# A change to a kernel

A Trainium2 kernel in raw Bass. Each change is traced through the code before it is run; then its result is given, and at the end why.

## The inputs

From the reference program:

~~~python
D_MODEL = 1024
BATCH = 1
SEQ = 256
DEPTH = 2
N_MIXERS = 2
N_CONV_LAYERS = (DEPTH + 1) // 2
N_ATTN_LAYERS = DEPTH // 2
D_FF = 2816
CONV_WIDTH = 3
HEAD_DIM = 64
N_HEADS = D_MODEL // HEAD_DIM
DILATION_GROUPS = ((128, 1), (512, 4), (2048, 16))
N_GROUPS = len(DILATION_GROUPS)
BLOCK = 128
N_BUCKETS = 32
MAX_EXACT = N_BUCKETS // 2
MAX_DISTANCE = 2048
RMS_EPS = 1e-6
NEG_INF = -1e30
DEPTH_2 = 1
RET_HEADS = 4
RET_DK = 128
RET_DV = D_MODEL // RET_HEADS
GDN_HEADS = 4
GDN_DK = 128
GDN_DV = D_MODEL // GDN_HEADS
CHUNK = 64
CONV_K = 4
N_GROUPS_2 = 4
EXPERTS_PER_GROUP = 4
TOP_K = 2
D_FF_EXPERT = 512
ROPE_BASE = 10000.0
NORM_EPS = 1e-6
L2_EPS = 1e-6
N_MOD = 6
RET_QK = RET_HEADS * RET_DK
RET_V = RET_HEADS * RET_DV
GDN_QK = GDN_HEADS * GDN_DK
GDN_V = GDN_HEADS * GDN_DV
IN_WIDTHS = (RET_QK, RET_QK, RET_V, RET_V, GDN_QK, GDN_QK, GDN_V, GDN_V, GDN_HEADS, GDN_HEADS, D_MODEL, D_MODEL)
D_IN = sum(IN_WIDTHS)
F32 = jnp.float32
_drawn_inputs = setup_inputs
def setup_inputs(seed=0):
    out = dict(first_inputs(seed))
    for name, value in second_inputs(seed + 1).items():
        if name != "x":
            out[name + "_2"] = value
    return out
def setup_inputs(seed=0):
    import zlib
    import numpy as np
    out = dict(_drawn_inputs(seed))
    spreads = {}
    factors = {'attn_q_gain': 7.848,
     'attn_k_gain': 7.566,
     'mod_b_2': 4.138,
     'norm_mix_w_2': 8.0,
     'gdn_a_log_2': 4.455,
     'gdn_dt_bias_2': 3.543,
     'gdn_norm_w_2': 8.0,
     'norm_ffn_w_2': 8.0,
     'b_group_2': 8.0,
     'b_router_2': 33.427}
    for name, (base, spread) in spreads.items():
        noise = np.random.default_rng([zlib.crc32(name.encode()), seed]).standard_normal(out[name].shape)
        drawn = base * np.exp(spread * noise) if base else spread * noise
        out[name] = jnp.asarray(drawn.astype(out[name].dtype))
    for name, factor in factors.items():
        out[name] = (out[name] * factor).astype(out[name].dtype)
    return out
~~~

## The kernel

This version passes the check below. Parts that the changes do not touch are left out, as marked.

~~~python
from contextlib import ExitStack
import numpy as np
import concourse.bass as bass
from concourse import mybir
F32 = mybir.dt.float32
F32R = mybir.dt.float32r
U32 = mybir.dt.uint32
ALU = mybir.AluOpType
ACT = mybir.ActivationFunctionType
AX_X = mybir.AxisListType.X
P = 128
T = 256
TT = T // P
D = 1024
KT = D // P
# ... lines 16 to 18 left out
EXPERTS, D_EXP = 16, 512
# ... lines 20 to 37 left out
U0 = {}
_at = 0
for _name, _n in (("ffn0", U_FFN), ("conv", U_CONV), ("conv_out", U_OUT), ("ffn1", U_FFN), ("ffn2", U_FFN),
                  ("att", U_ATT), ("att_out", U_OUT), ("ffn3", U_FFN), ("mix", U_MIX), ("mix_out", U_OUT),
                  ("moe", 3 * N_MOE)):
    U0[_name] = _at
# ... lines 44 to 46 left out
for _name, _n in (("ffn1", 16), ("mix", 16), ("ffn2", 16), ("conv", 24), ("nmix2", 8), ("nffn2", 8), ("c", 8),
# ... lines 48 to 67 left out
def build(nc, a, out):
    with ExitStack() as ctx:
        sems = {}
        ORDER = {
            "start_pool": (("eps_set", 1), ("ones_set", 1), ("zero_set", 1), ("gd_pad", 2), ("gx_zeroed", 2), ("back_ready", 2)),
            "start_scalar": (("first_hi", 1), ("cs_ready", 1)),
            "start_vector": (("first_lo", 1), ("bias_masked", 1)),
            "mix_scalar": (("wab_hi", 1), ("gab_sb", 1), ("gd_abs", 1), ("gd_exp", 2), ("gd_beta", 1), ("gd_tok0", 2), ("gd_sq", 2), ("gd_rms", 1), ("gd_egc", 2),
                           ("gd_decay", 2), ("gd_qkT", 4), ("gd_vtok0", 2), ("gd_at_copy", 2), ("ret_qkT", 4), ("gd_w_copy", 1),
                           ("gd_u_copy0", 2), ("gd_s_copy", 2), ("ret_ss0", 4), ("go_ss0", 4), ("ret_rms0", 1), ("go_rms0", 1),
                           ("ret_ss1", 4), ("go_ss1", 4), ("ret_rms1", 1), ("go_rms1", 1)),
            "mix_vector": (("wab_lo", 1), ("gd_x", 2), ("gd_small", 17), ("gd_ldb", 1), ("gd_tok1", 2), ("gd_ss", 2), ("gd_rstd", 2), ("gd_l2", 2),
                           ("gd_gc_copy", 2), ("gd_gld", 1), ("gd_rel", 8), ("gd_mask", 2), ("gd_a", 8), ("gd_off0", 2), ("gd_vtok1", 2),
                           ("gd_off1", 2), ("gd_u_copy1", 2), ("ret_dec0", 4), ("ret_dec1", 4), ("gd_vnew", 2), ("ret_rstd0", 1),
                           ("ret_y0", 4), ("go_rstd0", 1), ("go_y0", 4), ("ret_rstd1", 1), ("ret_y1", 4), ("go_rstd1", 1), ("go_y1", 4)),
            "mix_tensor": (("gab_T", 1), ("gab_mm", 1), ("gd_turned", 2), ("gd_gc", 1), ("gd_gb", 2), ("gd_qk_turned", 1), ("gd_vt0", 1), ("gd_kk", 2), ("gd_qk", 2),
                           ("gd_vt1", 1), ("gd_at", 2), ("ret_turned", 2), ("gd_w", 1), ("ret_score0", 2), ("gd_u", 2), ("ret_score1", 2),
                           ("gd_s", 1), ("gd_out0", 1), ("ret_out0", 1), ("gd_ws", 1), ("gd_out1", 1), ("ret_out1", 1)),
            "landed_a": (("bias_tile0", 256), ("gathered0", 64)),
            "landed_b": (("bias_tile1", 256), ("gathered1", 64)),
            "landed_c": (("wab_in", 16), ("gathered2", 64)),
# ... lines 89 to 105 left out
        def S(name):
            name = COUNTER.get(name, name)
            if name not in sems:
                sems[name] = ctx.enter_context(nc.semaphore(name))
            return sems[name]
# ... lines 111 to 136 left out
        def ffn_memory(sc, tag):
# ... lines 138 to 140 left out
            m["silu"] = [sb(f"{tag}_silu{i}", [P, 512], F32, sc) for i in range(2)]
# ... lines 142 to 189 left out
        with ExitStack() as sc:
# ... lines 191 to 209 left out
            sm = sb("sm", [P, 40, 8], F32, sc)
            wab = sb("wab", [P, KT, 8], F32, sc)
            wab_hi = sb("wab_hi", [P, KT, 8], F32R, sc)
            wab_lo = sb("wab_lo", [P, KT, 8], F32R, sc)
# ... lines 214 to 270 left out
            before = sb("before", [P, TT, EXPERTS], F32, sc)
# ... lines 272 to 307 left out
        def round_ahead(act, first, units=(0, 1)):
            for u in (first + i for i in units):
                round_unit(act, u)
                done.add(("a", u))
        def split_ahead(dve, first, units=(0, 1)):
            for u in (first + i for i in units):
                split_unit(dve, u)
                done.add(("s", u))
        def round_unit(act, u):
            if ("a", u) in done:
                return
            act.wait_ge(S(f"raw_loaded{u % RAW}"), 32 * (u // RAW + 1))
            if u >= SPLIT:
                act.wait_ge(S("pair_used"), u - SPLIT + 1)
            nc.scalar.activation(hi[u % SPLIT][:, :], raw[u % RAW][:, :], ACT.Copy).then_inc(S("hi_ready"), 1)
        def split_unit(dve, u):
            if ("s", u) in done:
                return
            dve.wait_ge(S("hi_ready"), u + 1)
            nc.vector.tensor_tensor(lo[u % RAW][:, :], raw[u % RAW][:, :], hi[u % SPLIT][:, :].bitcast(F32),
                                    ALU.subtract).then_inc(S("lo_ready"), 1)
        HALF = slice(0, UNIT // 2), slice(UNIT // 2, UNIT)
        def round_first_unit(act, half):
            act.wait_ge(S("raw_loaded0" if half else "first_loaded"), 32)
            nc.scalar.activation(hi[0][:, HALF[half]], raw[0][:, HALF[half]], ACT.Copy).then_inc(S("hi_ready" if half else "first_hi"), 1)
# ... lines 333 to 342 left out
        def warm(n, bank):
            for _ in range(n):
# ... lines 345 to 363 left out
        def out_pair(pe, u, parts, turn_first):
# ... lines 365 to 369 left out
            o_hi, o_lo, k0, _ = parts[0]
            out_products(u, o_hi, o_lo, k0, False, False, [(0, 1), (1, 1)]).then_inc(S("pair_used"), 1)
            o_hi, o_lo, k0, _ = parts[1]
# ... lines 373 to 408 left out
        EARLY = {"ffn0": 0, "conv": 1, "ffn1": 2, "ffn2": 3, "ffn3": 4, "mix": 5}
# ... lines 410 to 414 left out
        def early_copy_act(act, stage, tmp, t):
            for i in range(2):
                wait_early(act, stage, t, i)
                nc.scalar.activation(tmp[:, t, i, :], ps[:, 2 * t + i, 0:T], ACT.Copy).then_inc(S("early_copy"), 1)
        def early_turn_pe(pe, stage, tmp):
            pe.wait_ge(S("early_copy"), {"conv": 4, "mix": 8}[stage])
# ... lines 421 to 425 left out
        def wait_early_turned(eng, stage, i):
            eng.wait_ge(S("early_turned"), {"conv": 0, "mix": 2}[stage] + i + 1)
# ... lines 428 to 513 left out
        def border_dve(dve, n, add, scale=None, between=lambda: None):
# ... lines 515 to 528 left out
        def whole_turn_act(act):
            for k in range(KT):
                act.wait_ge(S("turned"), TURN_AT["turned", WHOLE] + 2 * (k // 2) + 2)
                nc.scalar.activation(val[:, k, :], ps[:, k // 2, (k % 2) * T:(k % 2) * T + T], ACT.Copy).then_inc(S("turned_val"), 1)
# ... lines 533 to 590 left out
        def ffn_act(act, f):
            m, last = f.mem, N_FFN - 1
            def first_silu(t):
                for ft in range(2):
                    wait_early(act, f.stage, t, ft)
                    nc.scalar.activation(m["silu"][0][:, piece(t, ft)], ps[:, 2 * t + ft, 0:P], ACT.Silu).then_inc(S("first_silu"), 1)
            def first_hi():
                act.wait_ge(S("first_turned"), f.base // N_FFN + 1)
                nc.scalar.activation(m["h_hi"][0][:, :, :].rearrange("p k t -> p (k t)"), ps[:, 5, :], ACT.Copy).then_inc(S("hid_hi"), 1)
            def lo_half(j, ft):
# ... lines 601 to 603 left out
                nc.scalar.activation(m["sum"][ft][:, :, :], ps[:, GU[ft][0]:GU[ft][1] + 1, T:2 * T], ACT.Copy).then_inc(S("gu_part"), 1)
            def silu(j):
                for ft in range(2):
                    act.wait_ge(S("gu_sum"), 2 * (f.after_prod(j) - 1) + ft + 1)
                    nc.scalar.activation(m["silu"][j % 2][:, ft * T:ft * T + T], m["sum"][ft][:, 0, :], ACT.Silu).then_inc(S("silu_ready"), 1)
            def hidden_hi(j):
# ... lines 610 to 612 left out
                nc.scalar.activation(m["h_hi"][j % 2][:, :, :].rearrange("p k t -> p (k t)"), m["prod"][j % 2][:, :],
                                     ACT.Copy).then_inc(S("hid_hi"), 1)
            round_unit(act, f.ab(1))
            first_silu(0)
            round_unit(act, f.ab(1) + 1)
            first_silu(1)
            round_unit(act, f.out(0))
            first_hi()
            for i in range(2, N_FFN):
                round_unit(act, f.ab(i))
                lo_half(i - 1, 0)
                round_unit(act, f.ab(i) + 1)
                lo_half(i - 1, 1)
                silu(i - 1)
                hidden_hi(i - 1)
                for j in f.outputs_at(i):
                    round_unit(act, f.out(j))
            round_unit(act, f.out(last - 1))
            lo_half(last, 0)
            round_unit(act, f.out(last))
            lo_half(last, 1)
            silu(last)
# ... lines 635 to 637 left out
        def ffn_dve(dve, f, mod_ring=None, mod_part=None, mod_acc=None, mod_n=0):
# ... lines 639 to 701 left out
            split_unit(dve, f.out(last))
# ... lines 703 to 707 left out
        def ffn_pe(pe, f, n, turn_second, turn_first, wait_half=None, bank_free=lambda: None, last_step=lambda: None):
            m = f.mem
            def gate_up(i, ft):
                u = f.ab(i) + ft
                if i == 1:
                    pe.wait_ge(S("first_prod"), 4 * (f.base // N_FFN) + 2 * ft + 2)
                else:
                    pe.wait_ge(S("gu_sum"), 2 * (f.after_prod(i) - 2) + ft + 1)
                pe_wait_unit(pe, u)
                w_hi, w_lo = (x.rearrange("p (k g n) -> p k g n", k=KT, g=2) for x in unit_parts(u))
                for k in range(KT):
                    for g in range(2):
                        nc.tensor.matmul(ps[:, GU[ft][g], :], w_hi[:, k, g, :], xT[:, k, :, :], start=k == 0, stop=False,
                                         skip_group_check=True)
                        last = nc.tensor.matmul(ps[:, GU[ft][g], 0:T], w_lo[:, k, g, :], xT_hi[:, k, :], start=False,
                                                stop=k == KT - 1, skip_group_check=True)
                last.then_inc(S("pair_used"), 1)
# ... lines 725 to 738 left out
            for i in range(1, N_FFN):
                for ft in range(2):
                    gate_up(i, ft)
# ... lines 742 to 747 left out
        LAST_OUT = [U0["ffn0"] + U_FFN - 1, U0["conv_out"] + U_OUT - 1, U0["ffn1"] + U_FFN - 1, U0["ffn2"] + U_FFN - 1,
                    U0["att_out"] + U_OUT - 1, U0["ffn3"] + U_FFN - 1, U0["mix_out"] + U_OUT - 1, U0["moe"] + 3 * N_MOE - 1]
# ... lines 750 to 765 left out
        F3 = Ffn("ffn3", 3, FM3, "mix", mod=3)
# ... lines 767 to 801 left out
        def gates_act(act):
            act.wait_ge(S("gate_sum"), 1)
            for c in range(4):
                nc.scalar.activation(gate_row[:, :, c * 256:c * 256 + 256], ps[:, ACC[c], :].rearrange("p (v n) -> p v n", v=2),
                                     ACT.Copy).then_inc(S("gate_row"), 1)
# ... lines 807 to 821 left out
        def out_act(act, u0):
            for m in range(U_OUT):
                round_unit(act, u0 + m)
        def out_dve(dve, u0):
            for m in range(U_OUT):
                split_unit(dve, u0 + m)
# ... lines 828 to 855 left out
        def conv_act(act):
            def copy(i):
                if i:
                    wait_used(act, U0["conv"] + 3 * i + 1)
                    act.wait_ge(S("conv_v"), i)
                else:
                    wait_early_turned(act, "conv", 1)
                nc.scalar.activation(c_sb[:, :, :].rearrange("p f t -> p (f t)"), ps[:, CB[i][1], :],
                                     ACT.Copy).then_inc(S("conv_c"), 1)
            for i in range(4):
                for part in range(3):
                    round_unit(act, U0["conv"] + 3 * i + part)
# ... lines 868 to 871 left out
                    if i and part == 1:
                        copy(i - 1)
            for m in range(U_OUT):
                round_unit(act, U0["conv_out"] + m)
                if m == 1:
                    copy(3)
            round_ahead(act, U0["ffn1"])
        def conv_dve(dve):
            nc.vector.memset(vpad[:, :, 0:2], 0.0).then_inc(S("conv_pad"), 1)
            dve.wait_ge(S("conv_pad"), 1)
            def mix(i):
# ... lines 883 to 906 left out
            for i in range(4):
                for part in range(3):
                    split_unit(dve, U0["conv"] + 3 * i + part)
                    if i and part == 1:
                        mix(i - 1)
            for m in range(U_OUT):
                split_unit(dve, U0["conv_out"] + m)
                if m == 1:
                    mix(3)
# ... lines 916 to 1056 left out
        def att_act(act, n):
            def post(ch):
                u = U0["att"] + 2 * ch
                wait_used(act, u + 1)
                g, c = ch // 6, ch % 6
                q = qk_index(ch)
                if is_qk(ch) and q >= 2:
                    act.wait_ge(S("qk_norm"), q - 1)
                for t in range(TT):
                    dst = stage[q % 2][:, t, :] if is_qk(ch) else vt[:, g, t, (c - 4) * 512:(c - 4) * 512 + 512]
                    nc.scalar.activation(dst, ps[:, 2 * (ch % 2) + t, :], ACT.Copy).then_inc(S("qkv_copy"), 1)
                if is_qk(ch):
                    act.wait_ge(S("qkv_copy"), 2 * ch + 2)
                    if q:
                        act.wait_ge(S("qk_ss"), q)
                    nc.scalar.activation(sqr[:, :, :], stage[q % 2][:, :, :], ACT.Square).then_inc(S("qk_sq"), 1)
                    act.wait_ge(S("qk_ss"), q + 1)
                    nc.scalar.activation(hrms[:, :], hss[:, :], ACT.Sqrt, bias=eps[:, 0:1], scale=1.0 / DH).then_inc(S("qk_rms"), 1)
            for ch in range(NCH):
                round_unit(act, U0["att"] + 2 * ch)
                round_unit(act, U0["att"] + 2 * ch + 1)
                if ch:
                    post(ch - 1)
# ... lines 1080 to 1087 left out
            post(NCH - 1)
            for s in range(2 * HEADS):
# ... lines 1090 to 1094 left out
                if t == 0:
# ... lines 1096 to 1098 left out
                    nc.scalar.activation(probT[0][:, :], ps[:, 5, :], ACT.Copy).then_inc(S("att_probT0"), 1)
# ... lines 1100 to 1102 left out
        def att_dve(dve, n):
# ... lines 1104 to 1128 left out
            for ch in range(NCH):
                split_unit(dve, U0["att"] + 2 * ch)
                split_unit(dve, U0["att"] + 2 * ch + 1)
# ... lines 1132 to 1194 left out
        def mix_sp(sp):
            src = a["w_in"].rearrange("o (k p) n -> p (o k) n", p=P)
            for m in range(8):
                u = U0["mix"] + m
                load_unit(sp, u, halves_k(u, src[:, :, GQKV + m * 256:GQKV + m * 256 + 256], KT))
            for c, (_, col) in enumerate(CHUNKS):
                for half in range(2):
                    u = U0["mix"] + 8 + 2 * c + half
                    load_unit(sp, u, halves_k(u, src[:, 4 * half:4 * half + 4, col:col + 512], 4))
            out_sp(sp, U0["mix_out"], a["w_out"].rearrange("o k n -> (o k) n"))
        def mix_pool(pool):
# ... lines 1206 to 1209 left out
            pool.dma_start(wab[:, :, :], a["w_in"].rearrange("o (k p) n -> p (o k) n", p=P)[:, :, GA:GA + 8]).then_inc(S("wab_in"), 16)
# ... lines 1211 to 1230 left out
        def mix_u(j):
            return U0["mix"] + 8 + j
        def chunk_half(pe, j, pair):
            c, half, u = j // 2, j % 2, mix_u(j)
# ... lines 1235 to 1251 left out
        def mix_proj_pe(pe, n, turn_second):
            early_units(pe, U0["mix"], n, turn_second)
            gates_pe(pe)
            early_turn_pe(pe, "mix", mix_tmp)
            for m in range(2, 8):
                if m >= CB2:
                    pe.wait_ge(S("gc_copy"), m - CB2 + 1)
                feat_unit(pe, U0["mix"] + m, m % CB2)
                if m == 3:
                    gab_pe(pe)
                if m == 4:
# ... lines 1263 to 1275 stand in the diff
                    gdn_at_pe(pe)
                if 6 <= j <= 11:
                    level_y_pe(pe, j - 5)
# ... lines 1279 to 1284 left out
                if j == 18:
                    ret_out_pe(pe, 1)
# ... lines 1287 to 1292 stand in the diff
                    gdn_qk_t_pe(pe)
                if 6 <= j <= 11:
# ... lines 1295 to 1307 left out
        def mix_out_pe(pe, turn_first):
# ... lines 1309 to 1315 left out
            out_pe(pe, U0["mix_out"], xT_hi, xT_lo, ready, turn_first, then)
        def gab_pe(pe):
            pe.wait_ge(S("wab_lo"), AT["wab_lo"] + 1)
            for k in range(KT):
                last = product(ps[0:8, 6, 0:T], wab_hi[:, k, :], wab_lo[:, k, :], xT_hi[:, k, :], xT_lo[:, k, :], k == 0, k == KT - 1)
# ... lines 1321 to 1326 left out
        def gdn_turn_pe(pe, t):
# ... lines 1328 to 1330 left out
            else:
                pe.wait_ge(S("gd_x"), AT["gd_x"] + 2)
# ... lines 1333 to 1336 left out
        def gdn_gates_pe(pe):
            pe.wait_ge(S("gd_tok0"), AT["gd_tok0"] + 2)
            pe.wait_ge(S("gd_tok1"), AT["gd_tok1"] + 2)
            pe.wait_ge(S("gd_ldb"), AT["gd_ldb"] + 1)
            const_wait(pe)
            for t in range(TT):
                nc.tensor.matmul(ps[:, 6, t * 4:t * 4 + 4], tri[:, :], sm[:, LD, t * 4:t * 4 + 4], start=True, stop=True, skip_group_check=True)
            nc.tensor.matmul(ps[:, 6, 16:20], ones[:, :], sm[:, LD, 0:4], start=True, stop=True, skip_group_check=True).then_inc(S("gd_gc"), 1)
            for t in range(TT):
                heads(lambda hd, c: nc.tensor.matmul(ps[:, 4 + t, c], ldB[:, t, hd, :], tri[:, :], start=True, stop=True,
                                                     skip_group_check=True)).then_inc(S("gd_gb"), 1)
        def gdn_qk_turn_pe(pe):
            pe.wait_ge(S("gd_l2"), AT["gd_l2"] + 2)
            pe.wait_ge(S("gd_gc_copy"), AT["gd_gc_copy"] + 2)
            pe.wait_ge(S("gd_rel"), AT["gd_rel"] + 8)
            for x in range(2):
                for hd in range(RH):
                    for t in range(TT):
                        c = (hd % 2) * T + t * P
                        ins = nc.tensor.transpose(ps[:, 4 + 2 * x + hd // 2, c:c + P], gqk[:, t, x, hd, :], ident[:, :])
            ins.then_inc(S("gd_qk_turned"), 1)
# ... lines 1358 to 1495 left out
        def mix_proj_act(act):
            def copy(m):
                if m < 2:
                    wait_early_turned(act, "mix", m)
                else:
                    wait_used(act, U0["mix"] + m)
                if m >= 2:
                    act.wait_ge(S("gc_conv"), m - 1)
                else:
                    act.wait_ge(S("gd_pad"), AT["gd_pad"] + 2)
                nc.scalar.activation(xpad[m % 2][:, :, GDN_TAPS - 1:T + GDN_TAPS - 1],
                                     ps[:, m % CB2, :].rearrange("p (f t) -> p f t", f=2), ACT.Copy).then_inc(S("gc_copy"), 1)
# ... lines 1508 to 1535 stand in the diff
                if m == 7:
                    gdn_sq_act(act, 0)
            def post(c):
# ... lines 1539 to 1544 left out
                for t in range(TT):
                    if t == 0:
                        act.wait_ge(S("proj_t0"), c + 1)
                    else:
                        wait_used(act, mix_u(2 * c + 1))
# ... lines 1550 to 1552 left out
                        act.wait_ge(S("rope_done"), 4)
                    dst = {"rq": rqk[:, 0, t, :], "rk": rqk[:, 1, t, :], "rv": rv[:, t, hs], "rg": sig[:, t, :],
                           "gz": gg[:, t, hs], "ga": sig[:, t, :], "gb": sig[:, t, :]}[kind[:2]]
# ... lines 1556 to 1562 stand in the diff
                    gdn_sq_act(act, 1)
# ... lines 1564 to 1569 stand in the diff
                    gdn_turned_act(act)
                    gdn_v_act(act)
                if p == 6:
# ... lines 1573 to 1580 stand in the diff
                    ret_copy_act(act, p - 13)
                if p == 14:
                    gdn_w_act(act)
# ... lines 1584 to 1590 left out
                    go_sums_act(act, 0)
                    ret_rms_act(act, 0)
                    go_rms_act(act, 0)
# ... lines 1594 to 1604 stand in the diff
            merged_hi_act(act, 1)
            round_unit(act, U0["mix_out"] + 2)
            round_unit(act, U0["mix_out"] + 3)
        def gdn_act(act):
            const_wait(act)
            act.wait_ge(S("gd_x"), AT["gd_x"] + 2)
# ... lines 1611 to 1615 left out
        def gdn_copy_act(act):
            act.wait_ge(S("gd_turned"), AT["gd_turned"] + 1)
            for x in range(2):
                nc.scalar.activation(flat(gqk[:, 0, x, :, :]), ps[:, 4 + x, :], ACT.Copy).then_inc(S("gd_tok0"), 1)
        def gdn_sq_act(act, t):
            if t:
                act.wait_ge(S("gd_tok1"), AT["gd_tok1"] + 2)
# ... lines 1623 to 1626 left out
        def gdn_rms_act(act):
            act.wait_ge(S("gd_ss"), AT["gd_ss"] + 2)
# ... lines 1629 to 1637 left out
        def gdn_turned_act(act):
            act.wait_ge(S("gd_qk_turned"), AT["gd_qk_turned"] + 1)
            for x in (1, 0):
                for b in range(2):
                    nc.scalar.activation(gT[:, x, 2 * b:2 * b + 2, :].rearrange("p h t -> p (h t)"), ps[:, 4 + 2 * x + b, :],
                                         ACT.Copy).then_inc(S("gd_qkT"), 1)
        def gdn_v_act(act):
            act.wait_ge(S("gd_vt0"), AT["gd_vt0"] + 1)
            for x in range(2):
                nc.scalar.activation(flat(gv[:, 0, 2 * x:2 * x + 2, :]), ps[:, 2 + x, :], ACT.Copy).then_inc(S("gd_vtok0"), 1)
        def gdn_at_act(act):
            for t in range(TT):
                act.wait_ge(S("gd_at"), AT["gd_at"] + t + 1)
                nc.scalar.activation(flat(amatT[:, t, :, :]), ps[:, 4 + t, :], ACT.Copy).then_inc(S("gd_at_copy"), 1)
        def gdn_qk_t_act(act):
            for t in range(TT):
                act.wait_ge(S("gd_qk_t"), t + 1)
                nc.scalar.activation(flat(dec[:, t, :, :]), ps[:, 2 + t, :], ACT.Copy).then_inc(S("gd_qkT2"), 1)
        def level_act(act, lv):
            for t in range(TT):
                act.wait_ge(S("gd_y"), 2 * (lv - 1) + t + 1)
                nc.scalar.activation(flat(ybuf[:, t, :, :]), ps[:, 4 + t, :], ACT.Copy).then_inc(S("gd_y_copy"), 1)
        def gdn_qg_act(act):
            act.wait_ge(S("gd_qg_t"), 1)
            nc.scalar.activation(flat(qgT[:, :, :]), ps[:, 2, :], ACT.Copy).then_inc(S("gd_qg_copy"), 1)
        def gdn_w_act(act):
            act.wait_ge(S("gd_w"), AT["gd_w"] + 1)
            nc.scalar.activation(flat(wT[:, :, :]), ps[:, 4, :], ACT.Copy).then_inc(S("gd_w_copy"), 1)
        def gdn_u_act(act):
            act.wait_ge(S("gd_u"), AT["gd_u"] + 1)
            for b in range(2):
                nc.scalar.activation(flat(u_sb[0][:, 2 * b:2 * b + 2, :]), ps[:, 4 + b, :], ACT.Copy).then_inc(S("gd_u_copy0"), 1)
        def gdn_s_act(act):
            act.wait_ge(S("gd_s"), AT["gd_s"] + 1)
            for b in range(2):
                nc.scalar.activation(flat(s_sb[:, 2 * b:2 * b + 2, :]), ps[:, 4 + b, :], ACT.Copy).then_inc(S("gd_s_copy"), 1)
        def ret_copy_act(act, x):
            act.wait_ge(S("ret_turned"), AT["ret_turned"] + x + 1)
            for b in range(2):
                nc.scalar.activation(qrT[:, x, 2 * b:2 * b + 2, :].rearrange("p h t -> p (h t)"), ps[:, 2 + b, :],
                                     ACT.Copy).then_inc(S("ret_qkT"), 1)
# ... lines 1679 to 1699 left out
        def merged_hi_act(act, hf):
            if hf:
                wait_used(act, mix_u(N_HALF - 1))
            for b in range(2):
                act.wait_ge(S("mo_turned"), 2 * hf + b + 1)
                nc.scalar.activation(xT_hi[:, 4 * hf + 2 * b:4 * hf + 2 * b + 2, :], ps[:, 2 + b, :].rearrange("p (k t) -> p k t", k=2),
                                     ACT.Copy).then_inc(S("mo_hi"), 1)
        def mix_proj_dve(dve):
            def conv(m):
# ... lines 1709 to 1711 left out
                for tap in range(GDN_TAPS):
                    if tap:
                        dve.wait_ge(S("gc_tap"), 6 * m + 2 * tap)
                    for f in range(2):
# ... lines 1716 to 1718 left out
                            ins = nc.vector.tensor_scalar(cacc2[:, f, :], x, w, None, ALU.mult)
                        else:
                            ins = nc.vector.scalar_tensor_tensor(cacc2[:, f, :], x, w, cacc2[:, f, :], ALU.mult, ALU.add)
# ... lines 1722 to 1729 stand in the diff
                if m in (2, 3):
# ... lines 1731 to 1744 stand in the diff
                dst = (gg if kind[:2] == "gb" else gr)[:, :, half * 512:half * 512 + 512]
# ... lines 1746 to 1752 stand in the diff
                if p == 1:
                    gdn_l2_dve(dve)
                if p == 4:
# ... lines 1756 to 1790 left out
                if p == 22:
                    gate(9)
# ... lines 1793 to 1799 stand in the diff
            split_unit(dve, U0["mix_out"] + 1)
            merged_lo_dve(dve, 1)
            split_unit(dve, U0["mix_out"] + 2)
            split_unit(dve, U0["mix_out"] + 3)
        def gdn_dve(dve):
            const_wait(dve)
            dve.wait_ge(S("gab_mm"), AT["gab_mm"] + 1)
            for t in range(TT):
                nc.vector.tensor_tensor(th(GX)[:, t, :], ps[:, 6, T + t * 8:T + t * 8 + 4], row(DTB, 4), ALU.add).then_inc(S("gd_x"), 1)
        def gdn_decay_dve(dve):
            steps = [0]
            def then(ins):
                steps[0] += 1
                ins.then_inc(S("gd_small"), 1)
                dve.wait_ge(S("gd_small"), AT["gd_small"] + steps[0])
            dve.wait_ge(S("gd_exp"), AT["gd_exp"] + 2)
            then(nc.vector.tensor_scalar(row(DEN), row(GEXP), 2.0, None, ALU.add))
            then(nc.vector.reciprocal(row(REC), row(DEN)))
            then(nc.vector.tensor_tensor(row(SFR), row(GEXP), row(REC), ALU.mult))
            then(nc.vector.tensor_tensor(row(SQ), row(SFR), row(SFR), ALU.mult))
            then(nc.vector.tensor_scalar(row(POLY), row(SQ), 1.0 / 17, None, ALU.mult))
            for n in (15, 13, 11, 9, 7, 5, 3):
                then(nc.vector.scalar_tensor_tensor(row(POLY), row(POLY), 1.0 / n, row(SQ), ALU.add, ALU.mult))
            then(nc.vector.scalar_tensor_tensor(row(LNP), row(POLY), 1.0, row(SFR), ALU.add, ALU.mult))
            then(nc.vector.tensor_scalar(row(RELU), row(GX), 0.0, None, ALU.max))
            then(nc.vector.scalar_tensor_tensor(row(SP_), row(LNP), 2.0, row(RELU), ALU.mult, ALU.add))
            for t in range(TT):
                then(nc.vector.scalar_tensor_tensor(th(LD)[:, t, :], th(SP_)[:, t, :], -1.0, row(EA, 4), ALU.mult, ALU.mult))
            nc.vector.tensor_copy(ldB[:, :, :, :].rearrange("p t h n -> p (t h) n"), spread(row(LD), P)).then_inc(S("gd_ldb"), 1)
        def gdn_copy_dve(dve):
            dve.wait_ge(S("gd_turned"), AT["gd_turned"] + 2)
            for x in range(2):
                nc.vector.tensor_copy(flat(gqk[:, 1, x, :, :]), ps[:, 6 + x, :]).then_inc(S("gd_tok1"), 1)
        def gdn_norm_dve(dve):
            for t in range(TT):
                dve.wait_ge(S("gd_sq"), AT["gd_sq"] + t + 1)
                nc.vector.tensor_reduce(sm[:, QSS0 + t, :], (amat, amatT)[t][:, :, :, :].rearrange("p t h n -> p (t h) n"), AX_X,
                                        ALU.add).then_inc(S("gd_ss"), 1)
        def gdn_l2_dve(dve):
            dve.wait_ge(S("gd_rms"), AT["gd_rms"] + 1)
            nc.vector.reciprocal(sm[:, QRSTD0:QRSTD0 + 2, :], sm[:, QRMS0:QRMS0 + 2, :]).then_inc(S("gd_rstd"), 1)
            dve.wait_ge(S("gd_rstd"), AT["gd_rstd"] + 1)
            nc.vector.tensor_scalar(sm[:, QRSTD0:QRSTD0 + 2, 0:4], sm[:, QRSTD0:QRSTD0 + 2, 0:4], DK ** -0.5, None,
                                    ALU.mult).then_inc(S("gd_rstd"), 1)
            dve.wait_ge(S("gd_rstd"), AT["gd_rstd"] + 2)
            dve.wait_ge(S("gd_tok0"), AT["gd_tok0"] + 2)
            dve.wait_ge(S("gd_tok1"), AT["gd_tok1"] + 2)
            for t in range(TT):
                v = gqk[:, t, :, :, :].rearrange("p x h n -> p (x h) n")
                nc.vector.tensor_tensor(v, v, spread(sm[:, QRSTD0 + t, :], DK), ALU.mult).then_inc(S("gd_l2"), 1)
# ... lines 1850 to 1982 left out
        N_POS = EXPERTS
# ... lines 1984 to 1986 left out
        RANK = {n: FIRST_RANK[KINDS[n]] + KINDS[1:n].count(KINDS[n]) for n in range(1, N_POS)}
        KEPT, LAST = N_POS - 2, N_POS - 1
# ... lines 1989 to 1996 left out
        SEQUENCE = (up(0) + down(0) + triple(1) + triple(4) + triple(7) + up(10) + up(11) + down(10) + up(12) + down(11) + up(13) + down(12)
# ... lines 1998 to 2001 left out
        LAST_UNIT = U0["moe"] + len(SEQUENCE) - 1
        GUU = {n: [UNIT_OF[n, "g", i] for i in range(4)] for n in range(N_POS)}
        DNU = {n: [UNIT_OF[n, "d", i] for i in range(2)] for n in range(N_POS)}
        BLOCKS, WIDTH, N_BLOCKS = {0: (0, 1)}, {0: P, 1: P}, 2
        for _n in sorted(range(1, N_POS), key=lambda n: GUU[n][3]):
            BLOCKS[_n] = ()
            for _w in WIDTHS[KINDS[_n]]:
                BLOCKS[_n] += (N_BLOCKS,)
                WIDTH[N_BLOCKS] = _w
                N_BLOCKS += 1
# ... lines 2012 to 2014 left out
        for _n in range(1, N_POS):
# ... lines 2016 to 2027 left out
        LIGHTS = [b for b in range(2, N_BLOCKS) if light(b)]
# ... lines 2029 to 2033 left out
        for _n in range(1, N_POS):
# ... lines 2035 to 2045 left out
        X_AFTER, _at = {}, LAST_UNIT
# ... lines 2047 to 2054 left out
        SINGLE_PAIR = {n: n % 2 for n in range(10, N_POS)}
        GU_PAIR, Y_PAIR = {0: 0, 1: 1}, {0: 0, 1: 2}
        for _n in range(1, N_POS):
# ... lines 2058 to 2075 left out
        TURN_AFTER, TURN_IN = {}, {}
# ... lines 2077 to 2084 left out
        def sum_due(n):
            return GUU[n][3] + 3
        def light_gate_due(n):
            return min(GUU[n][3] + 4, LAST_UNIT)
        INNER_DUE = {b: u + 3 for u, b in TURN_AFTER.items()}
        INNER_DUE.update({b: u + 3 for u, b in TURN_IN.items()})
# ... lines 2091 to 2093 left out
        for _n in sorted((n for n in range(1, N_POS) if n not in (KEPT, LAST)), key=y_due):
# ... lines 2095 to 2151 left out
        def moe_pool(pool):
# ... lines 2153 to 2190 left out
            for u in range(FIRST_ROUTED, LAST_UNIT + 1):
# ... lines 2192 to 2247 left out
        def router_act(act):
            act.wait_ge(S("router_const"), 80)
            nc.scalar.activation(rw_hi[:, :, :], rw[:, :, :], ACT.Copy).then_inc(S("rw_hi"), 1)
        def moe_act(act):
            u0 = U0["moe"]
            def token_rows(t):
                act.wait_ge(S("x_back0"), AT[f"x_back{t}"] + 1)
                for c in range(2):
                    nc.scalar.activation(xtok[:, t, c * 512:c * 512 + 512], ps[:, 6 + c, :], ACT.Copy).then_inc(S("xtok0"), 1)
            def silu(n):
                for b in BLOCKS[n]:
                    if light(b):
                        continue
                    if n == 0 and b == 0:
                        act.wait_ge(S("dense_up"), AT["dense_up"] + 1)
                    else:
                        wait_used(act, GUU[n][3])
                    if b >= 2:
                        act.wait_ge(S("e_turned"), b - 1)
                    nc.scalar.activation(prod[b % 2][:, :], ps[:, gu_bank(b), :], ACT.Silu).then_inc(S("e_silu"), 1)
                    if n == 0:
                        yield
            def lower_half(n):
                for b in BLOCKS[n]:
                    if light(b):
                        wait_used(act, GUU[n][3])
                        if LIGHTS.index(b):
                            act.wait_ge(S("e_prod"), LIGHTS[LIGHTS.index(b) - 1] + 1)
                        nc.scalar.activation(halves[0:H, :, :], ps[H:P, gu_bank(b):gu_bank(b) + 2, :], ACT.Copy).then_inc(S("e_lower"), 1)
            def light_silu(n):
                for b in BLOCKS[n]:
                    if light(b):
                        act.wait_ge(S("e_sum"), LIGHTS.index(b) + 1)
                        act.wait_ge(S("e_turned"), b - 1)
                        nc.scalar.activation(prod[b % 2][0:H, :], halves[0:H, 0, :], ACT.Silu).then_inc(S("e_silu"), 1)
            def inner_hi(b):
                act.wait_ge(S("e_turned"), b + 1)
                if b >= 6:
                    wait_used(act, DNU[POSITION[b - 4]][1])
                elif b >= 4:
                    wait_used(act, DNU[0][1])
                nc.scalar.activation(inner(0, b), turned_inner(b), ACT.Copy).then_inc(S("e_hi"), 1)
            def y_copy(b):
# ... lines 2291 to 2294 left out
                if light(b):
                    nc.scalar.activation(ysb[i % YS][0:H, :].rearrange("p (c n) -> p c n", c=2), ps[H:P, y_bank(b):y_bank(b) + 2, :],
                                         ACT.Copy).then_inc(S("y_lower"), 1)
                    return
                for c in range(2):
                    nc.scalar.activation(ysb[i % YS][:, c * 512:c * 512 + 512], ps[:, y_bank(b) + c, :], ACT.Copy).then_inc(S("y_copied"), 1)
            def x_hi(q):
                act.wait_ge(S("x_parted"), q + 1)
                dst, src = x_part(q, 0)
                nc.scalar.activation(dst, src, ACT.Copy).then_inc(S("x_part_hi"), 1)
            def dense_copy(t):
                if t:
                    wait_used(act, DNU[0][1])
                else:
                    act.wait_ge(S("dense_y"), AT["dense_y"] + 1)
# ... lines 2310 to 2331 stand in the diff
            token_rows(0)
            act.wait_ge(S("rt_sx"), AT["rt_sx"] + 1)
            nc.scalar.activation(R("se", 4), R("sx", 4), ACT.Exp).then_inc(S("rt_exp1"), 1)
            round_unit(act, u0 + 3)
            token_rows(1)
            round_unit(act, u0 + 4)
            round_unit(act, u0 + 5)
            dense_silu = silu(0)
            next(dense_silu)
            inner_hi(0)
            round_unit(act, FIRST_ROUTED)
            next(dense_silu)
            inner_hi(1)
            round_unit(act, FIRST_ROUTED + 1)
            dense_copy(0)
            for u in range(FIRST_ROUTED + 2, LAST_UNIT + 1):
# ... lines 2348 to 2354 stand in the diff
            for c in range(2):
                nc.scalar.activation(kept_hi[:, c * 512:c * 512 + 512], ps[:, y_bank(BLOCKS[KEPT][0]) + c, :], ACT.Copy).then_inc(S("kept_hi"), 1)
            wait_used(act, DNU[LAST][1])
            for c in range(2):
                nc.scalar.activation(last_hi[:, c * 512:c * 512 + 512], ps[:, y_bank(BLOCKS[LAST][0]) + c, :], ACT.Copy).then_inc(S("last_hi"), 1)
# ... lines 2360 to 2363 left out
        def moe_dve(dve):
# ... lines 2365 to 2376 left out
            split_unit(dve, u0 + 2)
# ... lines 2378 to 2392 left out
                then(nc.vector.tensor_reduce(R2("sm", 4)[:, t, :], epick[:, t, :, :].rearrange("p g e -> p e g"), AX_X, ALU.add))
# ... lines 2394 to 2409 left out
            split_unit(dve, u0 + 3)
# ... lines 2411 to 2447 left out
            def sum_halves(n):
                for b in BLOCKS[n]:
                    if light(b):
                        dve.wait_ge(S("e_lower"), LIGHTS.index(b) + 1)
                        nc.vector.tensor_tensor(halves[0:H, :, :], ps[0:H, gu_bank(b):gu_bank(b) + 2, :], halves[0:H, :, :],
                                                ALU.add).then_inc(S("e_sum"), 1)
            def light_gate(n):
                for b in BLOCKS[n]:
                    if light(b):
                        dve.wait_ge(S("e_silu"), b + 1)
                        dve.wait_ge(S("e_sum"), LIGHTS.index(b) + 1)
                        wait_weight(dve, b)
                        nc.vector.scalar_tensor_tensor(prod[b % 2][0:H, :], prod[b % 2][0:H, :], slot_column(b, 2),
                                                       halves[0:H, 1, :], ALU.mult, ALU.mult).then_inc(S("e_prod"), 1)
# ... lines 2462 to 2470 left out
            def gate_up(n):
                for b in BLOCKS[n]:
                    if not light(b):
                        wait_weight(dve, b)
                        gated(b, slot_column(b, 2))
            def inner_lo(b):
                dve.wait_ge(S("e_hi"), b + 1)
                nc.vector.tensor_tensor(inner(1, b), turned_inner(b),
                                        inner(0, b).bitcast(F32), ALU.subtract).then_inc(S("e_lo"), 1)
# ... lines 2480 to 2483 left out
            def add_dense(t):
                dve.wait_ge(S("dacc"), AT["dacc"] + 2 * t + 2)
# ... lines 2486 to 2506 stand in the diff
            ins.then_inc(S("info_ready"), 1)
            split_unit(dve, u0 + 4)
            inner_lo(0)
# ... lines 2510 to 2514 left out
            split_unit(dve, u0 + 5)
            gated(1, R("dw", 1)[:, 1:2])
            split_unit(dve, FIRST_ROUTED)
            inner_lo(1)
# ... lines 2519 to 2525 stand in the diff
            due(LAST_UNIT + 1)
            due(LAST_UNIT + 2)
# ... lines 2528 to 2589 left out
        def moe_pe(pe, n0, turn_second):
# ... lines 2591 to 2757 left out
            pe.wait_ge(S("e_lo"), N_BLOCKS)
# ... lines 2759 to 2766 left out
        def _(sp):
# ... lines 2768 to 2787 left out
        def _(pool):
# ... lines 2789 to 2798 left out
        GAIN = {0: gain("ffn1"), 1: gain("mix"), 2: gain("ffn2"), 3: gain("ffn1", 1), 4: gain("mix", 1), 6: gain("ffn2", 1)}
        @block.scalar
        def _(act):
# ... lines 2802 to 2841 left out
        def _(dve):
# ... lines 2843 to 2874 left out
            border_dve(dve, 8, add_gated(dve, U0["mix_out"] + 3, 0, gv_flat, 0))
# ... lines 2876 to 2884 left out
        def _(pe):
# ... lines 2886 to 2982 left out
~~~

## The check

Each version is built for the chip and then run in the instruction-level simulator with its race detector on. The run must end, and the outputs must be finite and agree with the reference within bounds. A version can fail by a data race, a semaphore race, a deadlock, NaN or inf, wrong values, a read of memory that it has not written, or a refusal by the build. The simulator fills memory that was never written with NaN and refuses most reads of bytes that still belong to an earlier tile.

## Change 1, to the kernel above

~~~diff
--- before.py
+++ after.py
@@ -1263,13 +1263,11 @@
                     gab_turn_pe(pe)
                 if m in (5, 6):
                     gdn_turn_pe(pe, m - 5)
-                if m == 7:
-                    gdn_gates_pe(pe)
             pe.wait_ge(S("gc_copy"), 6)
             for j in range(N_HALF):
                 chunk_half(pe, j, 0)
-                if j == 2:
-                    gdn_qk_turn_pe(pe)
+                if j == 0:
+                    gdn_gates_pe(pe)
                 if j == 3:
                     gdn_scores_pe(pe)
                 if j == 4:
@@ -1287,6 +1285,8 @@
                 if j == 23:
                     merged_turn_pe(pe, 0)
                 chunk_half(pe, j, 1)
+                if j == 2:
+                    gdn_qk_turn_pe(pe)
                 if j in (2, 3):
                     gdn_v_turn_pe(pe, j - 2)
                 if j == 5:
@@ -1508,28 +1508,30 @@
             def silu(m):
                 act.wait_ge(S("gc_conv"), m + 1)
                 nc.scalar.activation(cfeat[:, 2 * m:2 * m + 2, :], cacc2[:, :, :], ACT.Silu).then_inc(S("gc_silu"), 1)
-            for m in range(8):
+            for m in range(3):
                 round_unit(act, U0["mix"] + m)
+            for m in range(2, 8):
+                if m != 6:
+                    round_unit(act, U0["mix"] + m + 1)
                 if m == 2:
                     early_copy_act(act, "mix", mix_tmp, 0)
                     early_copy_act(act, "mix", mix_tmp, 1)
                     gates_act(act)
                     copy(0)
                 if m == 3:
+                    act.wait_ge(S("wab_in"), 16)
+                    nc.scalar.activation(wab_hi[:, :, :], wab[:, :, :], ACT.Copy).then_inc(S("wab_hi"), 1)
                     silu(0)
                 if m == 4:
                     silu(1)
                 if m >= 4:
                     silu(m - 2)
-                if m >= 2:
-                    copy(m - 1)
-                if m == 2:
-                    act.wait_ge(S("wab_in"), 16)
-                    nc.scalar.activation(wab_hi[:, :, :], wab[:, :, :], ACT.Copy).then_inc(S("wab_hi"), 1)
+                copy(m - 1)
                 if m == 4:
                     act.wait_ge(S("gab_T"), AT["gab_T"] + 1)
                     nc.scalar.activation(gab, ps[0:8, 6, 0:T], ACT.Copy).then_inc(S("gab_sb"), 1)
                 if m == 5:
+                    round_unit(act, U0["mix"] + 7)
                     gdn_act(act)
                 if m == 6:
                     gdn_copy_act(act)
@@ -1556,7 +1558,9 @@
                     func = {"rg": ACT.Silu, "gz": ACT.Silu, "ga": ACT.Sigmoid, "gb": ACT.Sigmoid}.get(kind[:2], ACT.Copy)
                     nc.scalar.activation(dst, ps[:, t, :], func).then_inc(S("proj_copy"), 1)
             for p in range(N_HALF):
-                round_unit(act, mix_u(p))
+                if p == 3:
+                    post(0)
+                round_unit(act, mix_u(p + 1))
                 if p == 0:
                     silu(6)
                     copy(7)
@@ -1564,6 +1568,10 @@
                 if p == 1:
                     silu(7)
                     gdn_rms_act(act)
+                if 8 <= p <= 13:
+                    level_act(act, p - 7)
+                if p >= 5 and p % 2:
+                    post((p - 3) // 2)
                 if p == 3:
                     gdn_decay_act(act)
                 if p == 4:
@@ -1573,8 +1581,6 @@
                     gdn_at_act(act)
                 if p == 7:
                     gdn_qk_t_act(act)
-                if 8 <= p <= 13:
-                    level_act(act, p - 7)
                 if p == 9:
                     gdn_qg_act(act)
                 if p in (13, 14):
@@ -1594,11 +1600,9 @@
                 if p == 20:
                     ret_sums_act(act, 1)
                     go_sums_act(act, 1)
+                if p == 21:
                     ret_rms_act(act, 1)
                     go_rms_act(act, 1)
-                if p >= 3 and p % 2:
-                    post((p - 3) // 2)
-            round_unit(act, U0["mix_out"])
             merged_hi_act(act, 0)
             post(len(CHUNKS) - 1)
             round_unit(act, U0["mix_out"] + 1)
@@ -1722,8 +1726,10 @@
                         if tap < GDN_TAPS - 1:
                             ins.then_inc(S("gc_tap"), 1)
                 ins.then_inc(S("gc_conv"), 1)
-            for m in range(8):
+            for m in range(3):
                 split_unit(dve, U0["mix"] + m)
+            for m in range(2, 8):
+                split_unit(dve, U0["mix"] + m + 1)
                 if m == 3:
                     dve.wait_ge(S("wab_hi"), AT["wab_hi"] + 1)
                     nc.vector.tensor_tensor(wab_lo[:, :, :], wab[:, :, :], wab_hi[:, :, :].bitcast(F32), ALU.subtract).then_inc(S("wab_lo"), 1)
@@ -1731,14 +1737,13 @@
                     conv(m - 2)
                 if m == 4:
                     conv(2)
+                if m == 5:
+                    gdn_dve(dve)
                 if m >= 4:
                     conv(m - 1)
-                if m == 5:
-                    gdn_dve(dve)
-                if m == 6:
-                    gdn_decay_dve(dve)
                 if m == 7:
                     gdn_copy_dve(dve)
+                    gdn_decay_dve(dve)
             def gate(c):
                 kind = CHUNKS[c][0]
                 half = int(kind[2])
@@ -1746,7 +1751,7 @@
                 dve.wait_ge(S("proj_copy"), 2 * c + 2)
                 nc.vector.tensor_tensor(dst, dst, sig[:, :, :], ALU.mult).then_inc(S("sig_used"), 1)
             for p in range(N_HALF):
-                split_unit(dve, mix_u(p))
+                split_unit(dve, mix_u(p + 1))
                 if p == 0:
                     conv(7)
                     gdn_norm_dve(dve)
@@ -1793,7 +1798,6 @@
                 if p == 23:
                     gate(10)
                     merge(dve, 0)
-            split_unit(dve, U0["mix_out"])
             merged_lo_dve(dve, 0)
             gate(11)
             merge(dve, 1)
@@ -2310,22 +2314,25 @@
                 for c in range(2):
                     nc.scalar.activation(dacc[:, t, c * 512:c * 512 + 512], ps[:, y_bank(t) + c, :], ACT.Copy).then_inc(S("dacc"), 1)
             def due(u):
-                for n in range(1, N_POS):
-                    if sum_due(n) == u:
-                        for _ in silu(n):
-                            pass
-                        lower_half(n)
-                    if light_gate_due(n) == u:
-                        light_silu(n)
-                for b in range(2, N_BLOCKS):
-                    if INNER_DUE[b] == u:
-                        inner_hi(b)
                 for b in Y_ORDER:
                     if y_due(POSITION[b]) == u:
                         y_copy(b)
                 for q in range(len(XPARTS)):
                     if X_AFTER[q] + 4 == u:
                         x_hi(q)
+                if u <= LAST_UNIT:
+                    round_unit(act, u)
+                for n in range(1, N_POS):
+                    if sum_due(n) == u:
+                        for _ in silu(n):
+                            pass
+                        lower_half(n)
+                for n in range(1, N_POS):
+                    if light_gate_due(n) == u:
+                        light_silu(n)
+                for b in range(2, N_BLOCKS):
+                    if INNER_DUE[b] == u:
+                        inner_hi(b)
             round_unit(act, u0 + 2)
             act.wait_ge(S("rt_gx"), AT["rt_gx"] + 1)
             nc.scalar.activation(R("ge", 4), R("gx", 4), ACT.Exp).then_inc(S("rt_exp0"), 1)
@@ -2348,7 +2355,6 @@
                 if u == FIRST_ROUTED + 3:
                     dense_copy(1)
                 due(u)
-                round_unit(act, u)
             due(LAST_UNIT + 1)
             due(LAST_UNIT + 2)
             wait_used(act, DNU[KEPT][1])
@@ -2486,21 +2492,24 @@
                 then(nc.vector.tensor_tensor(dacc[:, t, :], dacc[:, t, :], gate_row[:, 1, :], ALU.mult))
                 then(nc.vector.tensor_tensor(h[:, t, :], h[:, t, :], dacc[:, t, :], ALU.add))
             def due(u):
-                for n in range(1, N_POS):
-                    if sum_due(n) == u:
-                        gate_up(n)
-                        sum_halves(n)
-                    if light_gate_due(n) == u:
-                        light_gate(n)
-                for b in range(2, N_BLOCKS):
-                    if INNER_DUE[b] == u:
-                        inner_lo(b)
                 for b in Y_ORDER:
                     if light(b) and y_due(POSITION[b]) == u:
                         y_sum(b)
                 for q in range(len(XPARTS)):
                     if X_AFTER[q] + 4 == u:
                         x_lo(q)
+                for n in range(1, N_POS):
+                    if sum_due(n) == u:
+                        gate_up(n)
+                        sum_halves(n)
+                for n in range(1, N_POS):
+                    if light_gate_due(n) == u:
+                        light_gate(n)
+                for b in range(2, N_BLOCKS):
+                    if INNER_DUE[b] == u:
+                        inner_lo(b)
+                if u <= LAST_UNIT:
+                    split_unit(dve, u)
             gated(0, R("dw", 1)[:, 0:1])
             for q in range(4):
                 ins = nc.vector.tensor_scalar(in_slot[:, q, :], slot_no[:, :], slot_f[:, q:q + 1], None, ALU.is_equal)
@@ -2519,7 +2528,6 @@
             split_unit(dve, FIRST_ROUTED + 1)
             for u in range(FIRST_ROUTED + 2, LAST_UNIT + 1):
                 due(u)
-                split_unit(dve, u)
                 for t in range(TT):
                     if u == GUU[HEAVY[1]][1 + t]:
                         add_dense(t)
~~~

### Trace

1. The hunks in order.
 - PE mix: `gdn_gates_pe` (banks 4, 5, 6) moves from m == 7 to the middle of j == 0; `gdn_qk_turn_pe` (banks 4 to 7) moves behind `chunk_half(pe, 2, 1)`.
 - ACT mix, first loop: rounding runs one unit ahead; the `wab_hi` copy moves to m == 3; unit 7 is rounded at m == 5.
 - ACT mix, p loop: `mix_u(p + 1)` is rounded, `post(0)` comes first at p == 3, later `post` and `level_act` move up, the second rms pair moves to p == 21, and the explicit mix_out round goes.
 - DVE mix: splits run one unit ahead, `gdn_dve` precedes `conv(4)`, and `gdn_decay_dve` moves to m == 7.
 - MoE ACT and DVE: `due` is reordered, with the round or split folded in.

2. Unit coverage. ACT rounds 0, 1, 2, then 3, 4, 5, 6 at m = 2..5, 7 inside m == 5, none at m == 6, and 8 at m == 7. The p loop rounds mix_u(1)..mix_u(24). `j == 23`, twelve two-half chunks and `mix_u(j) = U0["mix"] + 8 + j` make mix_u(24) = mix + 32, the first mix_out unit. DVE splits 0..2, 3..8, then the same p range. `hi_ready` and `lo_ready` count in unit order on both queues, so the removed mix_out calls are replaced.

3. Rounding waits `pair_used >= u - SPLIT + 1`, and the value of SPLIT is left out. Can it be bounded? The passing MoE code does `inner_hi(0)`, `round_unit(act, FIRST_ROUTED)`, then the second `dense_silu` and `inner_hi(1)`. FIRST_ROUTED appears to be u0 + 6, after four up and two down units. With SPLIT = 2 that round would need down unit u0 + 4 used, which would need block 1's inner values, not yet produced. That would hang the passing code if each down unit serves both blocks. SPLIT is therefore taken as at least 3.

4. First ACT loop with SPLIT = 3.
 - m = 2: round 3 needs unit 0 used, an early unit; the early copies and copy(0), copy(1) follow.
 - m = 3: round 4 needs unit 1; `wab_hi` follows. DVE at m = 3 splits 4, then waits `wab_hi`, and PE's `gab_pe` after unit 3 waits `wab_lo`. ACT needs neither before reaching it.
 - m = 4: silu(1) meets conv(1), silu(2) meets conv(2), whose gc_copy of 3 came at m = 3. `gab_T` comes from PE after unit 3. No cycle.
 - m = 5: round 6 needs unit 3, round 7 needs unit 4, and PE's `gab_turn_pe` needs `gab_sb` from m = 4. `gdn_act` waits `gd_x` 2, which DVE posts at m = 5 after split 6 and before conv(4).
 - m = 7: round 8 needs unit 5. conv(5) at DVE m = 6 needs split 7, whose round preceded it.

5. Could moving `gdn_decay_dve` starve the gates? `gdn_gates_pe` waits `gd_tok0` (ACT m = 6), `gd_tok1` and `gd_ldb` (both DVE m = 7). DVE m = 7 needs round 8, conv(6) with copy(6), `gd_turned` 2 from PE m = 6, and `gd_exp` 2 from ACT m = 5. All precede PE's j == 0 stop, and unit 8 is split first. Banks 4 to 7 were drained by the tok0 and tok1 copies that the gates wait for, so the PSUM pairing which the Trainium skill's PSUM page calls a collision is ordered by those semaphores. Chunk sums are read by `post` from `ps[:, t, :]`, banks 0 and 1, apart from the gates' banks.

6. Chunk banks and `post`. Is ACT's round now ahead of the `post` that frees banks 0 and 1? Round mix_u(p+1) needs mix_u(p-2) used.
 - p = 3: `post(0)` waits mix_u(1), then round 4 needs mix_u(1).
 - p = 5: round 6 needs mix_u(3), chunk 1, which needs only post(0); then post(1).
 - p = 6: round 7 needs mix_u(4), freed by post(1).
 - p = 23: round 24 needs mix_u(21), chunk 10, freed by post(9) at p = 21. It holds throughout; with SPLIT = 2 p = 5 would hang, but step 3 excludes that.

7. The qk turn. ACT p = 4 rounds mix_u(5), which needs mix_u(2), before `gdn_turned_act`. mix_u(2) finishes before the moved turn. Its waits on `gd_l2`, `gd_gc_copy` and `gd_rel` concern DVE phases whose placement is partly left out. `gdn_l2_dve` is at p == 1, split mix_u(2), round needing unit 7: satisfied. `gd_qk_turned` and `gd_vt0` then feed ACT p = 4, and `gdn_scores_pe` in j == 3 follows that.

8. Look-ahead bound for helpers. A PE helper between the pairs of j may depend on phases p <= j + 1; one after the second pair on p <= j + 2. `level_y_pe(j - 5)` at j = 6 feeds `level_act(p - 7)` at p = 8, whose round 9 needs mix_u(6). The level-1 y is issued before that unit's second pair, so it completes. A consumer of `gd_y_copy` after the pair meets p = j + 2 exactly. Last trip: j = 11 and p = 13, round 14 needs mix_u(11), likewise. `gdn_qk_t_pe` at j == 5 follows its second pair; ACT p = 7 first does post(2), needing mix_u(5). `gdn_at_pe` at j == 4 depends on `gd_a`, whose DVE phase is left out; it must be p <= 5.

9. `ret_rms_act(act, 1)` moves behind `post(9)`. Could post(9) wait a `sig_used` that DVE gives only after `ret_rms1`? gate(9) is at p == 22 and gate(10) at p == 23; the placement of gate(8) and of the second rstd is left out. No printed line forms that cycle.

10. MoE `due` on ACT. Round u needs u - 3 used; silu at `sum_due` = GUU[n][3] + 3 waits that same unit, so putting the round first adds no earlier requirement. `inner_hi` at a turn unit + 3 also follows u - 3. `y_copy` and `x_hi` come first on ACT, `y_sum` and `x_lo` first on DVE, so `y_lower` and `x_part_hi` meet their consumers.

11. Separate loops for `sum_due` and `light_gate_due`: is the `e_silu` order by block broken? Sums at GUU + 3 and lights at GUU + 4 of different experts share no trip: no two experts' last up units differ by one, and the clip to LAST_UNIT moves no light gate. DVE runs `gate_up`, `sum_halves`, `light_gate`, `inner_lo`, then split u. ACT has already rounded u before silu, so DVE's waits resolve in ACT's order.

12. Weighing. No buffer is rewritten under fewer waits, and no semaphore count changes. The riskiest access is the gates' writes of banks 4 to 6 at j == 0, closed by the `gd_tok0`, `gd_tok1` and `gd_ldb` waits. The remaining danger is a deadlock from the one-unit advance through hidden phases (steps 8 and 9), possible but not shown. The forecast is a pass.

Verdict before the run: it passes the check (chance of passing: 74 in 100).

### Result

The version failed with a data race.

~~~text
RaceCondition: Single-core race (core 0)
READ(sm) without proper synchronization with prior op WRITE(sm) which is DVE instruction #973, but this READ is only synchronized with DVE instructions through #971.
Prior Instruction I-6220 : DVE TensorScalarPtr wait:S[mix_scalar]>=5 out=[dt.float32@sm_set+128:[[320, 128], [1, 8]]] in=[dt.float32@sm_set+120:[[320, 128], [1, 8]], 2] op0=AluOpType.add reverse0=False op1=AluOpType.bypass reverse1=False apply_transpose=False is_tensor_scalar_addr=False is_scalar_tensor_tensor=False is_tensor_tensor_scan=False negate_second_output=False  update:S[mix_vector]++1
Current Instruction I-6222 : DVE Reciprocal wait:S[mix_vector]>=4 out=[dt.float32@sm_set+136:[[320, 128], [1, 8]]] in=[dt.float32@sm_set+128:[[320, 128], [1, 8]]]  update:S[mix_vector]++1
~~~

## Trying a fix

The message says that the `Reciprocal` reads `row(DEN)` in `sm` while ordered only through DVE instruction #971; its writer, the add, is #973. `ORDER["mix_vector"]` turns `AT` into offsets on one shared semaphore: `wab_lo` 1 and `gd_x` 2 make 3, so the first `then` waits for 4. The diff puts `gdn_decay_dve` behind `gdn_copy_dve` at m == 7, while the table still lists `gd_tok1` after `gd_small` and `gd_ldb`. The two copies now bring the semaphore to 4 and 5, and the add to 6; a wait for 4 counts only the first copy. A repair must list `gd_tok1` before `gd_small`. Swapping the calls back would also do, but would undo the move. The printed moves in `mix_scalar` and `mix_tensor` keep their listed order.

~~~diff
--- before.py
+++ after.py
@@ -77,5 +77,5 @@
                            ("gd_u_copy0", 2), ("gd_s_copy", 2), ("ret_ss0", 4), ("go_ss0", 4), ("ret_rms0", 1), ("go_rms0", 1),
                            ("ret_ss1", 4), ("go_ss1", 4), ("ret_rms1", 1), ("go_rms1", 1)),
-            "mix_vector": (("wab_lo", 1), ("gd_x", 2), ("gd_small", 17), ("gd_ldb", 1), ("gd_tok1", 2), ("gd_ss", 2), ("gd_rstd", 2), ("gd_l2", 2),
+            "mix_vector": (("wab_lo", 1), ("gd_x", 2), ("gd_tok1", 2), ("gd_small", 17), ("gd_ldb", 1), ("gd_ss", 2), ("gd_rstd", 2), ("gd_l2", 2),
                            ("gd_gc_copy", 2), ("gd_gld", 1), ("gd_rel", 8), ("gd_mask", 2), ("gd_a", 8), ("gd_off0", 2), ("gd_vtok1", 2),
                            ("gd_off1", 2), ("gd_u_copy1", 2), ("ret_dec0", 4), ("ret_dec1", 4), ("gd_vnew", 2), ("ret_rstd0", 1),
~~~

`gd_tok1` then covers counts 4 and 5, `gd_small` 6 to 22 and `gd_ldb` 23, so the reciprocal waits for 6, the add's own increment. The total stays 23 and `gd_ss` keeps its offset, so later entries are untouched. The waits of `gdn_gates_pe` and `gdn_l2_dve` follow the table. What could still fail is a deadlock or race in left-out phases, especially around the moved `post` and second rms pair; a pass is the likelier outcome. Chance of passing: 80 in 100.

The patched version passed the check.

The pass confirms the table order: the first `gd_small` wait is now for the add's own increment (the patched version was not run on a chip). It cures the fault and gives up none of the change. "A repair must list `gd_tok1` before `gd_small`" is too strong: as the next sentence allows, swapping the calls would also do. That swap would undo only the order of the two calls, not the whole move: `gdn_decay_dve` would stay at m == 7. That `AT` follows `ORDER`, and that `mix_scalar` and `mix_tensor` keep their order, rests partly on left-out lines.

## Why change 1 failed

A wait on a shared counter is right only if its count cannot be reached before the increment that it is meant for. That rule comes from the code: `S` maps a name through `COUNTER`, and the `gd_small` waits add a step to `AT`. Before the change, decay ran at m == 6 and the copies at m == 7, as the row listed them.

A chip would likely be harmed too: the Trainium skill's VectorE page measures stale reads between consecutive DVE ops without a semaphore (this kernel on a chip: not run).

The trace in hindsight. Step 5 stopped short. It asked whether moving `gdn_decay_dve` could starve the gates, answered "All precede PE's j == 0 stop", and then turned to the PSUM banks. It never checked the waits inside `gdn_decay_dve`, `dve.wait_ge(S("gd_small"), AT["gd_small"] + steps[0])`, against the copies now issued ahead of them.

Step 12 then stated "no semaphore count changes". The totals are unchanged, but the order of increments on one counter changed, and that fixes what each count means. Its "No buffer is rewritten under fewer waits" is false for the rows of `sm` that `gdn_decay_dve` writes, such as `row(POLY)`, whose waits are two short, and "The remaining danger is a deadlock" left out the race that the run met.

The printed `ORDER` table, with `name = COUNTER.get(name, name)` in `S`, shows names grouped into counters and the sequence each needs. Setting the new DVE sequence `gd_x`, `gd_tok1`, `gd_small`, `gd_ldb` beside the `"mix_vector"` row exposes the mismatch before any run.

The deadlock worries of steps 8 and 9 did not come about: the patched version keeps those moves and ends. Step 3's bound on SPLIT remains an inference.

To carry over. When a change reorders instructions on an engine whose named counts share one semaphore through an order table, compare the new issue sequence with that table entry by entry, because a wait may be met by another name's increments.
